# Two-layer network with retention heads, causal convolution and routed experts

A Trainium2 kernel in raw Bass, and a series of changes to it. Each change is traced through the code, then its result is given.

The kernel takes 512 tokens of width 1024 through four retention heads, a routed mixture of 32 experts, a convolution module of width 31 and a second expert stage. SP streams weights into a six-slot `ring`, GpSimd gathers and scatters token blocks, the Tensor engine does matmuls and transposes into the eight banks of `ps`, and the Scalar and Vector engines empty those banks. The head loop runs `HEADS` times, and the expert loop runs `total` times over blocks of 32 tokens, with `total` read from `cum` at run time. Each engine has its own instruction stream, and only semaphore counts order one engine against another. Buffers such as `oT`, `sg`, `a_e` and `y_e` exist once and are reused in every iteration.

## The inputs

The reference program's inputs, by name, type and shape:

~~~text
x: float32 [1, 512, 1024]
positions: int32 [1, 512]
norm_mix_g: float32 [2, 1024]
norm_ffn_g: float32 [2, 1024]
ret_w_in: float32 [1, 1024, 6144]
ret_head_g: float32 [1, 2048]
ret_w_out: float32 [1, 2048, 1024]
conv_w_pw1: float32 [1, 1024, 2048]
conv_b_pw1: float32 [1, 2048]
conv_w_dw: float32 [1, 31, 1024]
conv_b_dw: float32 [1, 1024]
conv_ln_g: float32 [1, 1024]
conv_ln_b: float32 [1, 1024]
conv_w_pw2: float32 [1, 1024, 1024]
conv_b_pw2: float32 [1, 1024]
moe_w_rg: float32 [2, 1024, 4]
moe_b_rg: float32 [2, 4]
moe_w_re: float32 [2, 1024, 32]
moe_b_re: float32 [2, 32]
moe_w_gate: float32 [2, 32, 1024, 512]
moe_w_up: float32 [2, 32, 1024, 512]
moe_w_down: float32 [2, 32, 512, 1024]
final_norm_g: float32 [1024]
~~~

## The kernel

This version passes the check below. Parts that the changes do not touch are left out, as marked.

~~~python
from contextlib import ExitStack
import numpy as np
import concourse.bass as bass
from concourse import mybir
ALU = mybir.AluOpType
ACT = mybir.ActivationFunctionType
F32 = mybir.dt.float32
I32 = mybir.dt.int32
U32 = mybir.dt.uint32
AX = mybir.AxisListType.X
P = 128
S = 512
D = 1024
NT = S // P
KT = D // P
HEADS, DK, DV = 4, 256, 512
QK, RV = HEADS * DK, HEADS * DV
WIDTH = 31
PAD = WIDTH - 1
NG, NPG = 4, 8
NE = NG * NPG
FF = 512
NL = 2
EPS = 1e-6
BLK = 32
QW = D // 4
NBLK = 64
BIG = 1.0e6
FAR = 1.0e30
SLOT = 4096
NSLOT = 6
C_ID, C_TRI, C_ONE, C_IOTA, C_MOD = 0, 128, 256, 384, 448
C_INV, C_QOFF, C_REV4, C_REV32, C_A, C_TOK = 576, 577, 578, 582, 614, 622
NCONST = 630
G_MIX, G_FFN, G_HEAD, B_PW1, B_DW, LN_G, LN_B, W_DW = 0, 16, 32, 48, 64, 72, 80, 88
NPAR = W_DW + KT * WIDTH
TWO_PI = 6.283185307179586
PI = 3.1415925
ROUND = 12582912.0
TURN = (6.28125, 0.0019350051879882812, 3.0199159819567e-07)
class Link:
    def __init__(self, eng, sem):
        self.eng, self.sem, self.n = eng, sem, 0
    def sent(self, ins):
        ins.then_inc(self.sem, 1)
        self.n = self.n + 1
    def wait(self):
        self.eng.wait_ge(self.sem, self.n)
    def done(self, ins):
        self.sent(ins)
        self.wait()
def program(nc, x_in, pos_in, const_in, decay_in, par_in, w_in, w_out, w_pw1, w_pw2, b_pw2,
            w_router, b_router, w_gate, w_up, w_down, g_final, out):
    with ExitStack() as ctx:
        def sb(name, shape, dt=F32):
            return ctx.enter_context(nc.sbuf_tensor(name, shape, dt))
        def sem(name):
            return ctx.enter_context(nc.semaphore(name))
        def sems(name, n):
            return [sem(f"{name}{i}") for i in range(n)]
        ps = ctx.enter_context(nc.psum_tensor("ps", [P, 8, 512], F32))
# ... lines 62 to 121 left out
        xn_dram = [nc.dram_tensor(f"xn_dram{l}", [4 * S, QW], F32, kind="Internal").ap() for l in range(NL)]
        y_dram = [nc.dram_tensor(f"y_dram{l}", [8 * S, QW], F32, kind="Internal").ap() for l in range(NL)]
# ... lines 124 to 143 left out
        trig_ready = sem("trig_ready")
        qk_mm, v_mm, sc_mm, g_mm, pv_mm, tr_mm, out_mm = (
            sem(n) for n in ("qk_mm", "v_mm", "sc_mm", "g_mm", "pv_mm", "tr_mm", "out_mm"))
        rot_ready, sT_ready, on_ready, x_added = (
            sem(n) for n in ("rot_ready", "sT_ready", "on_ready", "x_added"))
        v_ready, sg_ready, oroot_ready, oT_ready = (
            sem(n) for n in ("v_ready", "sg_ready", "oroot_ready", "oT_ready"))
# ... lines 151 to 156 left out
        def both(name):
            return sems(name, NL)
# ... lines 159 to 161 left out
        scopied = both("scopied")
        gathered, scattered, idx_copied, t1_mm, hgT_ready, gu_mm, silu_ready, act_ready, t2_mm, aT_ready, \
            y_mm, y_ready = (
                both(n) for n in ("gathered", "scattered", "idx_copied", "t1_mm", "hgT_ready", "gu_mm",
                                  "silu_ready", "act_ready", "t2_mm", "aT_ready", "y_mm", "y_ready"))
        after_ret = [128, 64, 64, 64, 0, 0]
        def expert_base(l, s):
            return after_ret[s] + l * (16 * NE // 2 + 16)
# ... lines 170 to 174 left out
        def _(sp):
            def load_columns(s, w, k, lo, n, at=0):
                dst = ring[:, s, 0:k * SLOT // k].rearrange("p (k c) -> p k c", k=k)[:, :, at:at + n]
                sp.dma_start(dst, w[:, bass.ds(lo, n)].rearrange("(k p) c -> p k c", p=P)) \
                    .then_inc(slot_loaded[s], 16)
            def load_rows(s, w, lo, n):
                k = n // P
                dst = ring[:, s, :].rearrange("p (k c) -> p k c", k=k)
                sp.dma_start(dst, w[bass.ds(lo, n), :].rearrange("(k p) c -> p k c", p=P)) \
                    .then_inc(slot_loaded[s], 16)
            def load_head_qk(h):
                load_columns(0, w_in, KT, h * DK, DK)
                load_columns(0, w_in, KT, h * DK + QK, DK, at=DK)
# ... lines 188 to 198 left out
            with sp.Fori(1, HEADS) as h:
# ... lines 200 to 204 left out
                load_columns(2, w_in, KT, h * DV + (2 * QK + RV), DV)
                sp.wait_ge(out_mm, 8 * h)
                load_rows(3, w_out, h * DV, DV)
            sp.wait_ge(qk_mm, 4 * HEADS)
# ... lines 209 to 212 left out
            load_rows(2, w_up[0, 1], 0, D)
            sp.wait_ge(out_mm, 8 * HEADS)
            load_rows(3, w_down[0, 1], 0, FF)
            for l in range(NL):
# ... lines 217 to 225 left out
                with sp.Fori(1, NE // 2) as pair:
                    for odd in range(2):
# ... lines 228 to 232 left out
                        load_rows(s_up, up_l, e * D, D)
                        sp.wait_ge(y_mm[l], upto)
                        load_rows(s_down, down_l, e * FF, FF)
                total = sp.value_load(cum[0:1, NE:NE + 1], min_val=NE, max_val=NBLK - 1)
                last = sp.value_load(cum[0:1, NE - 1:NE], min_val=1, max_val=NBLK - 1)
                if l == 0:
                    sp.wait_ge(gu_mm[l], last)
                    load_columns(pw1_slot[0], w_pw1, KT, 0, 512)
                    load_columns(pw1_slot[2], w_pw1, KT, 1024, 512)
                    sp.wait_ge(y_mm[l], last)
                    load_columns(pw1_slot[1], w_pw1, KT, 512, 512)
                    sp.wait_ge(gu_mm[l], total)
                    load_columns(pw1_slot[3], w_pw1, KT, 1536, 512)
                    load_columns(pw2_slot[0], w_pw2, KT, 0, 512)
                    sp.wait_ge(y_mm[l], total)
                    load_columns(pw2_slot[1], w_pw2, KT, 512, 512)
                sp.wait_ge(scattered[l], 16 * total)
                for i in range(NT):
                    sp.dma_start(ytile[i], y_dram[l].rearrange("(t r) c -> t (r c)", r=8)[i * P:(i + 1) * P, :]) \
# ... lines 252 to 268 left out
        def _(pool):
            pool.dma_start(area_b[:, 0:S].bitcast(I32), pos_in.partition_broadcast(P)).then_inc(pos_loaded, 16)
            pool.dma_start(par[:, :], par_in).then_inc(par_loaded, 16)
            pool.dma_start(wr[:, :, :, :], w_router).then_inc(par_loaded, 16)
            pool.dma_start(rows[0:1, 0:D], b_pw2).then_inc(par_loaded, 16)
            pool.dma_start(rows[0:1, D:D + NL * (NG + NE)], b_router).then_inc(par_loaded, 16)
            pool.memset(hg[:, :], 0.0).then_inc(pool_link, 1)
            pool.wait_ge(pool_link, 1)
            gather_bound, scatter_bound = pool.to_reg(4 * S - 1), pool.to_reg(8 * S - 1)
            for l in range(NL):
                def gather(t):
                    pool.tensor_copy(idx_g[:, :], idx[:, 1, bass.ds(t, 1)]).then_inc(idx_copied[l], 1)
                    pool.wait_ge(idx_copied[l], 1 + t)
                    pool.nop(nofuse=True)
                    pool.indirect_dma_start(
                        hg[:, :], None, xn_dram[l], bass.IndirectOffsetOnAxis(ap=idx_g[:, :].bitcast(U32), axis=0),
                        bounds_check=gather_bound, oob_is_err=False).then_inc(gathered[l], 16)
                def scatter(t):
                    pool.tensor_copy(idx_s[:, :], idx[:, 0, bass.ds(t, 1)]).then_inc(scopied[l], 1)
                    pool.wait_ge(scopied[l], 1 + t)
                    pool.wait_ge(y_ready[l], 1 + t)
                    pool.nop(nofuse=True)
                    pool.indirect_dma_start(
                        y_dram[l], bass.IndirectOffsetOnAxis(ap=idx_s[:, :].bitcast(U32), axis=0), y_e[:, :], None,
                        bounds_check=scatter_bound, oob_is_err=False).then_inc(scattered[l], 16)
                pool.wait_ge(idx_ready[l], 1)
                pool.wait_ge(xn_stored[l], 16)
                total = pool.value_load(cum[0:1, NE:NE + 1], min_val=NE, max_val=NBLK - 1)
                gather(0)
                pool.wait_ge(t1_mm[l], 1)
                gather(1)
                with pool.Fori(0, total) as t:
                    pool.wait_ge(t1_mm[l], t + 2)
                    gather(t + 2)
                    scatter(t)
                    pool.wait_ge(scattered[l], 16 * t + 16)
        @block.scalar
        def _(act):
            link = Link(act, act_link)
            def norm_roots(n, x_ready):
                for i in range(NT):
                    x_ready(i)
                    link.done(nc.scalar.activation(xn[:, i, :], x[:, i, :], ACT.Square, accum_out=ss[:, i:i + 1]))
                    nc.scalar.activation(rt[:, i:i + 1], ss[:, i:i + 1], ACT.Sqrt, bias=eps,
                                         scale=1.0 / D).then_inc(root_ready, 1)
            def norm_turned(n, gain):
                for k in range(0, KT, 2):
                    act.wait_ge(hT_mm, KT * n + k + 1)
                    nc.scalar.activation(hT[:, k, :], ps[:, k, :], ACT.Copy,
                                         scale=par[:, gain + k:gain + k + 1]).then_inc(hT_even, 1)
            def expert_blocks(l):
                act.wait_ge(exp_arg[l], 1)
                nc.scalar.activation(small[:, 48:64], small[:, 48:64], ACT.Exp).then_inc(exp_ready[l], 1)
                act.wait_ge(exp_arg[l], 2)
                nc.scalar.activation(small[:, 48:52], small[:, 48:52], ACT.Exp).then_inc(exp_ready[l], 1)
                act.wait_ge(cum_ready[l], 1)
                total = act.value_load(cum[0:1, NE:NE + 1], min_val=NE, max_val=NBLK - 1)
                with act.Fori(0, total) as t:
                    act.wait_ge(gu_mm[l], t + 1)
                    nc.scalar.activation(sg_e[:, :], ps[:, 2, 0:P], ACT.Silu).then_inc(silu_ready[l], 1)
                    act.wait_ge(t2_mm[l], t + 1)
                    nc.scalar.copy(aT_e[:, :], ps[:, 3, 0:P]).then_inc(aT_ready[l], 1)
                    act.wait_ge(y_mm[l], t + 1)
                    nc.scalar.copy(y_e[:, :], ps[:, 4, 0:QW]).then_inc(y_ready[l], 1)
                    act.wait_ge(scattered[l], 16 * t + 16)
            act.wait_ge(const_loaded, 16)
            act.wait_ge(par_loaded, 64)
            act.wait_ge(pad_zero, 1)
            norm_roots(0, lambda i: act.wait_ge(x_loaded[i], 16))
            norm_turned(0, G_MIX)
            act.wait_ge(trig_arg, 1)
            nc.scalar.activation(trig[:, :, :], trig[:, :, :], ACT.Sin).then_inc(trig_ready, 1)
            with act.Fori(0, HEADS) as h:
                for i in range(NT):
                    act.wait_ge(v_mm, 4 * h + (i + 1))
                    nc.scalar.copy(v[:, i, :], ps[:, 4 + i, :]).then_inc(v_ready, 1)
                for i in range(NT):
                    act.wait_ge(g_mm, 4 * h + (i + 1))
                    nc.scalar.activation(sg[:, i, :], ps[:, i, :], ACT.Silu).then_inc(sg_ready, 1)
                for i in range(NT):
                    act.wait_ge(pv_mm, 4 * h + (i + 1))
                    nc.scalar.activation(oT[:, i, :], ps[:, 4 + i, :], ACT.Square,
                                         accum_out=ss[:, i:i + 1]).then_inc(act_head, 1)
                    act.wait_ge(act_head, 4 * h + (i + 1))
                    nc.scalar.activation(rt[:, i:i + 1], ss[:, i:i + 1], ACT.Sqrt, bias=eps,
                                         scale=1.0 / DV).then_inc(oroot_ready, 1)
                for f in range(NT):
                    act.wait_ge(tr_mm, 4 * h + (f + 1))
                    nc.scalar.activation(oT[:, f, :], ps[:, f, :], ACT.Copy,
                                         scale=par[:, bass.ds(4 * h + (G_HEAD + f), 1)]).then_inc(oT_ready, 1)
                act.wait_ge(out_mm, 8 * h + 8)
            norm_roots(1, lambda i: act.wait_ge(x_added, 8 * (HEADS - 1) + 2 * (i + 1) if i < 2 else 8 * HEADS))
            norm_turned(1, G_FFN)
            expert_blocks(0)
            norm_roots(2, lambda i: act.wait_ge(combined, i + 1))
            norm_turned(2, G_MIX + KT)
            for c in range(KT):
                act.wait_ge(pw1_mm, 2 * c + 2)
                if c >= 2:
                    act.wait_ge(u_ready, c - 1)
                nc.scalar.activation(sig[:, c % 2, :], ps[:, 2 * (c % 4) + 1, :], ACT.Sigmoid,
                                     bias=par[:, B_PW1 + KT + c:B_PW1 + KT + c + 1]).then_inc(sig_ready, 1)
            for i in range(NT):
                act.wait_ge(lnroot_ready, 2 * i + 1)
                nc.scalar.activation(rt[:, i:i + 1], mv[:, 2 * i + 1:2 * i + 2], ACT.Sqrt,
                                     bias=eps).then_inc(lnscale_ready, 1)
                act.wait_ge(lnroot_ready, 2 * i + 2)
                nc.scalar.activation(xn[:, i, :], ps[:, 2 * i:2 * i + 2, :].rearrange("p b s -> p (b s)"),
                                     ACT.Identity, bias=ss[:, i:i + 1], scale=rstd[:, i:i + 1]) \
                    .then_inc(zn_ready, 1)
            for k in range(KT):
                act.wait_ge(ztb_mm, k + 1)
                nc.scalar.activation(hT[:, k, :], ps[:, k, :], ACT.Silu, bias=par[:, LN_B + k:LN_B + k + 1],
                                     scale=par[:, LN_G + k:LN_G + k + 1]).then_inc(zh_ready, 1)
            norm_roots(3, lambda i: act.wait_ge(x2_added, NT + i + 1))
            norm_turned(3, G_FFN + KT)
            expert_blocks(1)
            norm_roots(4, lambda i: act.wait_ge(combined, NT + i + 1))
        @block.tensor
        def _(pe):
            def turn_norm(n):
                for k in range(KT):
                    for i in range(NT):
                        if k == 0:
                            pe.wait_ge(xn_ready, 4 * n + i + 1)
                        last = nc.tensor.transpose(ps[:, k, i * P:(i + 1) * P], xn[:, i, k * P:(k + 1) * P], ident)
                    last.then_inc(hT_mm, 1)
            def wait_norm(n):
                pe.wait_ge(hT_even, 4 * (n + 1))
                pe.wait_ge(hT_odd, 4 * (n + 1))
            def route(l):
                for i in range(NT):
                    at = ps[:, 0, i * 64:i * 64 + NG + NE]
                    for k in range(KT):
                        nc.tensor.matmul(at, hT[:, k, i * P:(i + 1) * P], wr[:, l, k, :], start=(k == 0), stop=False)
                    last = nc.tensor.matmul(at, const[0:1, C_ONE:C_ONE + P],
                                            rows[0:1, D + l * (NG + NE):D + (l + 1) * (NG + NE)],
                                            start=False, stop=True)
                last.then_inc(logit_mm[l], 1)
                pe.wait_ge(onehot_ready[l], 1)
                nc.tensor.matmul(ps[:, 5, 0:8 * NE], tri, onehot[:, :], start=True, stop=False)
                nc.tensor.matmul(ps[:, 5, 0:8 * NE], ones, before[:, 0:8 * NE], start=False, stop=True)
                nc.tensor.matmul(ps[:, 6, 0:NE], ones, before[:, 8 * NE:9 * NE], start=True, stop=True) \
                    .then_inc(rank_mm[l], 1)
                pe.wait_ge(spread_ready[l], 1)
                for j in range(8):
                    last = nc.tensor.matmul(ps[:, 7, 0:P], slot_hot[:, j, :], block_hot[:, j, :],
                                            start=(j == 0), stop=(j == 7))
                last.then_inc(idx_mm[l], 1)
            def turn_block(l, t):
                pe.wait_ge(gathered[l], 16 * t + 16)
                for c in range(2):
                    last = nc.tensor.transpose(ps[:, 1, c * P:(c + 1) * P], hg[:, c * P:(c + 1) * P], ident)
                last.then_inc(t1_mm[l], 1)
            def one_block(l, t, pair, s_gate, s_up, s_down):
                gate_up = ring[:, s_gate:s_gate + 2, :].rearrange("p w (k f) -> p w k f", k=KT)
                down = ring[:, s_down, :].rearrange("p (k d) -> p k d", k=4)
                pe.wait_ge(hgT_ready[l], t + 1)
                for s in (s_gate, s_up):
                    pe.wait_ge(slot_loaded[s], 16 * pair + (expert_base(l, s) + 16))
                for k in range(KT):
                    for g in range(4):
                        last = nc.tensor.matmul(ps[32 * g:32 * g + 32, 2, 0:256], hgT[:, k, :],
                                                gate_up[:, :, k, g * P:(g + 1) * P],
                                                start=(k == 0), stop=(k == KT - 1), tile_position=(0, 32 * g))
                last.then_inc(gu_mm[l], 1)
                turn_block(l, t + 1)
                pe.wait_ge(act_ready[l], t + 1)
                nc.tensor.transpose(ps[:, 3, 0:P], a_e[:, :], ident).then_inc(t2_mm[l], 1)
                pe.wait_ge(aT_ready[l], t + 1)
                pe.wait_ge(slot_loaded[s_down], 16 * pair + (expert_base(l, s_down) + 16))
                for k in range(4):
                    for g in range(4):
                        last = nc.tensor.matmul(ps[32 * g:32 * g + 32, 4, 0:256], aT_e[:, k * BLK:(k + 1) * BLK],
                                                down[:, k, g * 256:(g + 1) * 256],
                                                start=(k == 0), stop=(k == 3), tile_position=(0, 32 * g))
                last.then_inc(y_mm[l], 1)
            def experts(l):
                turn_block(l, 0)
                with pe.Fori(0, NE // 2) as pair:
                    for odd in range(2):
                        slots = slots_of[odd]
                        first = pe.value_load(cum[0:1, bass.ds(2 * pair + odd, 1)], min_val=0, max_val=NBLK - 2)
                        after = pe.value_load(cum[0:1, bass.ds(2 * pair + (odd + 1), 1)], min_val=1, max_val=NBLK - 1)
                        with pe.Fori(first, after) as t:
                            one_block(l, t, pair, *slots)
            pe.wait_ge(const_loaded, 16)
            turn_norm(0)
            wait_norm(0)
            with pe.Fori(0, HEADS) as h:
                pe.wait_ge(slot_loaded[0], 32 * h + 32)
                for m in range(4):
                    for k in range(KT):
                        last = nc.tensor.matmul(ps[:, m, :], ring[:, 0, k * 512 + m * P:k * 512 + (m + 1) * P],
                                                hT[:, k, :], start=(k == 0), stop=(k == KT - 1))
                    last.then_inc(qk_mm, 1)
                pe.wait_ge(slot_loaded[1], 16 * h + 16)
                for i in range(NT):
                    for k in range(KT):
                        last = nc.tensor.matmul(ps[:, 4 + i, :], hT[:, k, i * P:(i + 1) * P],
                                                ring[:, 1, k * 512:(k + 1) * 512], start=(k == 0), stop=(k == KT - 1))
                    last.then_inc(v_mm, 1)
                pe.wait_ge(rot_ready, 4 * h + 4)
                for j in range(NT):
                    pe.wait_ge(v_ready, 4 * h + (j + 1))
                    for d in range(2):
                        last = nc.tensor.matmul(ps[:, 4 + j, 0:S - j * P], kT[:, d, j * P:(j + 1) * P],
                                                qT[:, d, j * P:S], start=(d == 0), stop=(d == 1))
                    last.then_inc(sc_mm, 1)
                pe.wait_ge(slot_loaded[2], 16 * h + 16)
                for i in range(NT):
                    for k in range(KT):
                        last = nc.tensor.matmul(ps[:, i, :], hT[:, k, i * P:(i + 1) * P],
                                                ring[:, 2, k * 512:(k + 1) * 512], start=(k == 0), stop=(k == KT - 1))
                    last.then_inc(g_mm, 1)
                pe.wait_ge(sT_ready, 4 * h + 4)
                for i in range(NT):
                    for j in range(i + 1):
                        last = nc.tensor.matmul(ps[:, 4 + i, :], sT[:, j, i * P:(i + 1) * P], v[:, j, :],
                                                start=(j == 0), stop=(j == i))
                    last.then_inc(pv_mm, 1)
                pe.wait_ge(on_ready, 4 * h + 4)
                for f in range(NT):
                    for i in range(NT):
                        last = nc.tensor.transpose(ps[:, f, i * P:(i + 1) * P], sg[:, i, f * P:(f + 1) * P], ident)
                    last.then_inc(tr_mm, 1)
                pe.wait_ge(slot_loaded[3], 16 * h + 16)
                pe.wait_ge(oT_ready, 4 * h + 4)
                for m in range(8):
                    i, n = m // 2, m % 2
                    for f in range(4):
                        last = nc.tensor.matmul(ps[:, m, :], oT[:, f, i * P:(i + 1) * P],
                                                ring[:, 3, f * D + n * 512:f * D + (n + 1) * 512],
                                                start=(f == 0), stop=(f == 3))
                    last.then_inc(out_mm, 1)
                pe.wait_ge(x_added, 8 * h + 8)
            turn_norm(1)
            wait_norm(1)
            route(0)
            experts(0)
            turn_norm(2)
            wait_norm(2)
            for c in range(KT):
                for half in range(2):
                    chunk = 2 * half + c // 4
                    s = pw1_slot[chunk]
                    if c % 4 == 0:
                        pe.wait_ge(slot_loaded[s], expert_base(1, s))
                    bank = 2 * (c % 4) + half
                    if c >= 4 and half == 0:
                        pe.wait_ge(u_ready, c - 3)
                    for k in range(KT):
                        at = k * 512 + (c % 4) * P
                        last = nc.tensor.matmul(ps[:, bank, :], ring[:, s, at:at + P], hT[:, k, :],
                                                start=(k == 0), stop=(k == KT - 1))
                    last.then_inc(pw1_mm, 1)
            pe.wait_ge(u_ready, KT)
            for c in range(KT):
                pe.wait_ge(z_ready, c + 1)
                for i in range(NT):
                    last = nc.tensor.transpose(ps[:, 2 * i + c // 4, (c % 4) * P:(c % 4 + 1) * P],
                                               z[:, c, i * P:(i + 1) * P], ident)
            last.then_inc(zt_mm, 1)
# ... lines 532 to 552 left out
        def _(dve):
            link = Link(dve, dve_link)
            V = nc.vector
            def scale_norm(n):
                for i in range(NT):
                    dve.wait_ge(root_ready, 4 * n + i + 1)
                    link.done(V.reciprocal(rstd[:, i:i + 1], rt[:, i:i + 1]))
                    if n < 4:
                        V.tensor_scalar(xn[:, i, :], x[:, i, :], rstd[:, i:i + 1], None, ALU.mult) \
                            .then_inc(xn_ready, 1)
                    else:
                        V.scalar_tensor_tensor(out=xn[:, i, :], in0=x[:, i, :], scalar=rstd[:, i:i + 1],
                                               in1=gfin[:, :], op0=ALU.mult, op1=ALU.mult).then_inc(xn_ready, 1)
            def turned_norm(n, gain):
                for k in range(1, KT, 2):
                    dve.wait_ge(hT_mm, KT * n + k + 1)
                    V.tensor_scalar(hT[:, k, :], ps[:, k, :], par[:, gain + k:gain + k + 1], None, ALU.mult) \
                        .then_inc(hT_odd, 1)
            def first_max(l, scores, best, rev, n, oh):
                shape = [P, NT, n]
                link.done(V.tensor_tensor(eq[:, :, 0:n], scores, best.unsqueeze(2).to_broadcast(shape), ALU.is_equal))
                link.done(V.tensor_tensor(eq[:, :, 0:n], eq[:, :, 0:n], rev.unsqueeze(1).to_broadcast(shape), ALU.mult))
                link.done(V.tensor_reduce(pick[:, :], eq[:, :, 0:n], AX, ALU.max))
                link.done(V.tensor_tensor(oh, eq[:, :, 0:n], pick[:, :].unsqueeze(2).to_broadcast(shape), ALU.is_equal))
# ... lines 577 to 640 left out
                link.done(V.tensor_tensor(block_hot[:, :, NBLK:2 * NBLK], block_hot[:, :, 0:NBLK],
                                          const[:, C_TOK:C_TOK + 8].unsqueeze(2).to_broadcast([P, 8, NBLK]), ALU.mult))
                V.tensor_tensor(block_hot[:, :, 0:NBLK], block_hot[:, :, 0:NBLK],
                                const[:, C_A:C_A + 8].unsqueeze(2).to_broadcast([P, 8, NBLK]), ALU.mult) \
                    .then_inc(spread_ready[l], 1)
                dve.wait_ge(idx_mm[l], 1)
                dve.wait_ge(spread_ready[l], 1)
                table = work[:, 0:4, :].rearrange("p j e -> p (j e)")
                link.done(V.tensor_scalar(table, ps[:, 7, 0:P], 0.0, BIG, ALU.is_equal, ALU.mult))
                link.done(V.tensor_tensor(table, table, ps[:, 7, 0:P], ALU.add))
                V.tensor_scalar(idx[:, :, 0:NBLK], table.rearrange("p (a b) -> p a b", a=2), 4.0, const[:, C_QOFF:C_QOFF + 1],
                                ALU.mult, ALU.add).then_inc(idx_ready[l], 1)
            def turned_block(l, t, gain):
                for c in range(2):
                    ins = V.tensor_tensor(
                        hgT[:, :, :].rearrange("p (q c) s -> p c q s", c=2)[:, c],
                        ps[:, 1, c * P:(c + 1) * P].rearrange("p (q s) -> p q s", q=4),
                        par[:, gain:gain + KT].rearrange("p (q c) -> p c q", c=2)[:, c].unsqueeze(2)
                        .to_broadcast([P, 4, BLK]), ALU.mult)
                ins.then_inc(hgT_ready[l], 1)
            def expert_blocks(l):
                gain = G_FFN + KT * l
                total = dve.value_load(cum[0:1, NE:NE + 1], min_val=NE, max_val=NBLK - 1)
                dve.wait_ge(t1_mm[l], 1)
                turned_block(l, 0, gain)
                with dve.Fori(0, total) as t:
                    dve.wait_ge(silu_ready[l], t + 1)
                    V.tensor_tensor(a_e[:, :], sg_e[:, :], ps[:, 2, P:2 * P], ALU.mult).then_inc(act_ready[l], 1)
                    dve.wait_ge(t1_mm[l], t + 2)
                    dve.wait_ge(gu_mm[l], t + 1)
                    turned_block(l, t + 1, gain)
            def combine(l):
                for i in range(NT):
                    dve.wait_ge(y_loaded[l][i], 16)
                    for k in range(2):
                        ins = V.scalar_tensor_tensor(out=x[:, i, :], in0=ytile[i][:, k * D:(k + 1) * D],
                                                     scalar=wts[:, k, i:i + 1], in1=x[:, i, :],
                                                     op0=ALU.mult, op1=ALU.add)
                        if k == 0:
                            link.done(ins)
                    ins.then_inc(combined, 1)
            V.memset(small[:, 0:4], EPS).then_inc(pad_zero, 1)
            link.done(V.memset(cum[:, 0:1], 0))
            link.done(V.memset(idx[:, :, NBLK:NBLK + 1], int(4 * BIG)))
            dve.wait_ge(const_loaded, 16)
            dve.wait_ge(pos_loaded, 16)
            ang, turns, low, wrap = (tmp[:, n, :] for n in range(4))
            sin, cos = trig[:, 0, :], trig[:, 1, :]
            link.done(V.tensor_copy(ang, area_b[:, 0:S].bitcast(I32)))
            link.done(V.tensor_scalar(ang, ang, const[:, C_INV:C_INV + 1], None, ALU.mult))
            link.done(V.tensor_scalar(turns, ang, 1.0 / TWO_PI, ROUND, ALU.mult, ALU.add))
            link.done(V.tensor_scalar(turns, turns, ROUND, None, ALU.subtract))
            for part in TURN:
                link.done(V.scalar_tensor_tensor(out=ang, in0=turns, scalar=-part, in1=ang, op0=ALU.mult, op1=ALU.add))
            link.done(V.tensor_scalar(low, ang, TWO_PI / 4, None, ALU.add))
            link.done(V.tensor_scalar(wrap, low, PI, -TWO_PI, ALU.is_gt, ALU.mult))
            link.done(V.tensor_tensor(low, low, wrap, ALU.add))
            link.done(V.tensor_scalar(sin, ang, PI, -PI, ALU.min, ALU.max))
            V.tensor_scalar(cos, low, PI, -PI, ALU.min, ALU.max).then_inc(trig_arg, 1)
            dve.wait_ge(par_loaded, 64)
            scale_norm(0)
            turned_norm(0, G_MIX)
            dve.wait_ge(trig_ready, 1)
            dve.wait_ge(decay_loaded, 16)
            with dve.Fori(0, HEADS) as h:
                for n, dst in enumerate((qT, kT)):
                    lo, hi = ps[:, 2 * n, :], ps[:, 2 * n + 1, :]
                    dve.wait_ge(qk_mm, 4 * h + (2 * n + 2))
                    if n == 1:
                        dve.wait_ge(rot_ready, 4 * h + 2)
                    V.tensor_tensor(tmp[:, 0, :], lo, cos, ALU.mult)
                    V.tensor_tensor(tmp[:, 1, :], hi, sin, ALU.mult)
                    V.tensor_tensor(tmp[:, 2, :], lo, sin, ALU.mult)
                    V.tensor_tensor(tmp[:, 3, :], hi, cos, ALU.mult).then_inc(dve_head, 1)
                    dve.wait_ge(dve_head, 2 * h + (n + 1))
                    V.tensor_tensor(dst[:, 0, :], tmp[:, 0, :], tmp[:, 1, :], ALU.subtract).then_inc(rot_ready, 1)
                    V.tensor_tensor(dst[:, 1, :], tmp[:, 2, :], tmp[:, 3, :], ALU.add).then_inc(rot_ready, 1)
                for j in range(NT):
                    dve.wait_ge(sc_mm, 4 * h + (j + 1))
                    V.tensor_tensor(sT[:, j, j * P:S], ps[:, 4 + j, 0:S - j * P],
                                    decay[:, bass.ds(h, 1), 0:S - j * P].rearrange("p a s -> p (a s)"),
                                    ALU.mult).then_inc(sT_ready, 1)
                for i in range(NT):
                    dve.wait_ge(oroot_ready, 4 * h + (i + 1))
                    V.reciprocal(rstd[:, i:i + 1], rt[:, i:i + 1]).then_inc(dve_norm, 1)
                    dve.wait_ge(dve_norm, 4 * h + (i + 1))
                    dve.wait_ge(sg_ready, 4 * h + (i + 1))
                    V.scalar_tensor_tensor(out=sg[:, i, :], in0=ps[:, 4 + i, :], scalar=rstd[:, i:i + 1],
                                           in1=sg[:, i, :], op0=ALU.mult, op1=ALU.mult).then_inc(on_ready, 1)
                for m in range(8):
                    i, n = m // 2, m % 2
                    dve.wait_ge(out_mm, 8 * h + (m + 1))
                    V.tensor_tensor(x[:, i, n * 512:(n + 1) * 512], x[:, i, n * 512:(n + 1) * 512], ps[:, m, :],
                                    ALU.add).then_inc(x_added, 1)
            dve.wait_ge(x_added, 8 * HEADS)
            scale_norm(1)
            turned_norm(1, G_FFN)
            route(0)
            expert_blocks(0)
            combine(0)
            scale_norm(2)
            turned_norm(2, G_MIX + KT)
            link.done(V.memset(uT[:, :, 0:PAD], 0.0))
            for pair in range(KT // 2):
                for c in (2 * pair, 2 * pair + 1):
                    dve.wait_ge(sig_ready, c + 1)
                    V.scalar_tensor_tensor(out=uT[:, c, PAD:PAD + S], in0=ps[:, 2 * (c % 4), :],
                                           scalar=par[:, B_PW1 + c:B_PW1 + c + 1], in1=sig[:, c % 2, :],
                                           op0=ALU.add, op1=ALU.mult).then_inc(u_ready, 1)
                dve.wait_ge(u_ready, 2 * pair + 2)
                for k in range(WIDTH):
                    for c in (2 * pair, 2 * pair + 1):
                        tap = par[:, W_DW + c * WIDTH + k:W_DW + c * WIDTH + k + 1]
                        if k == 0:
                            ins = V.tensor_scalar(z[:, c, :], uT[:, c, 0:S], tap, par[:, B_DW + c:B_DW + c + 1],
                                                  ALU.mult, ALU.add)
                        else:
                            dve.wait_ge(dve_conv, 2 * (pair * (WIDTH - 1) + k - 1) + c % 2 + 1)
                            ins = V.scalar_tensor_tensor(out=z[:, c, :], in0=uT[:, c, k:k + S], scalar=tap,
                                                         in1=z[:, c, :], op0=ALU.mult, op1=ALU.add)
# ... lines 761 to 784 left out
_NAMES = ("x_in", "pos_in", "const_in", "decay_in", "par_in", "w_in", "w_out", "w_pw1", "w_pw2", "b_pw2",
# ... lines 786 to 807 left out
def kernel(**inputs):
# ... lines 809 to 812 left out
    def columns(w):
        return w.reshape(-1, P).T
# ... lines 815 to 829 left out
    aps = [nc.dram_tensor(n, arrays[n].shape, mybir.dt.from_np(arrays[n].dtype), kind="ExternalInput").ap()
           for n in _NAMES]
    out = nc.dram_tensor("out", (S, D), F32, kind="ExternalOutput").ap()
# ... lines 833 to 836 left out
~~~

## The check

Each version is built for the chip and then run in the instruction-level simulator with its race detector on. The run must end, and the outputs must be finite and agree with the reference within bounds. A version can fail by a data race (a PSUM bank conflict among them), a semaphore race, a deadlock, NaN or inf, wrong values, a read of memory that it has not written, or a refusal by the build. The simulator fills memory that was never written with NaN and refuses most reads of bytes that still belong to an earlier tile.

## Change 1, to the kernel above

~~~diff
--- before.py
+++ after.py
@@ -300,8 +300,8 @@
                 with pool.Fori(0, total) as t:
                     pool.wait_ge(t1_mm[l], t + 2)
                     gather(t + 2)
+                    pool.wait_ge(scattered[l], 16 * t)
                     scatter(t)
-                    pool.wait_ge(scattered[l], 16 * t + 16)
         @block.scalar
         def _(act):
             link = Link(act, act_link)
~~~

The wait on `scattered` in the GpSimd block loop moves from after `scatter(t)`, at `16 * t + 16`, to before it, at `16 * t`. Two things are to be checked: whether each scatter has finished reading `idx_s` and `y_e` before either is rewritten, and whether the last scatter of a layer, no longer awaited in this loop, is complete before anything depends on it.

GpSimd rewrites `idx_s` with the `pool.tensor_copy` at the head of `scatter(t)`, now behind `pool.wait_ge(scattered[l], 16 * t)`. Each scatter adds 16, so at that count scatters 0 to t - 1 are complete; for t = 0 the count is 0. The Scalar engine writes `y_e`, and its iteration still closes with `act.wait_ge(scattered[l], 16 * t + 16)`, so the copy for block t + 1 follows scatter t. Neither buffer is rewritten while a scatter reads it.

The last scatter, t = total - 1, brings the count to `16 * total`. SP loads `ytile` from `y_dram[l]` behind `sp.wait_ge(scattered[l], 16 * total)`, and `combine(l)` waits for `y_loaded[l][i]`. The Scalar engine leaves its block loop at the same count. For layer 1 GpSimd first waits at `pool.wait_ge(idx_ready[l], 1)`, which the Vector engine's stream raises behind `combine(0)`. The rows are complete before they are read, and `idx_s` is free before the next layer.

Verdict: it passes the check.

Result: the version passed the check.

## Change 2, on top of change 1

~~~diff
--- before.py
+++ after.py
@@ -325,12 +325,14 @@
                 total = act.value_load(cum[0:1, NE:NE + 1], min_val=NE, max_val=NBLK - 1)
                 with act.Fori(0, total) as t:
                     act.wait_ge(gu_mm[l], t + 1)
+                    act.wait_ge(act_ready[l], t)
                     nc.scalar.activation(sg_e[:, :], ps[:, 2, 0:P], ACT.Silu).then_inc(silu_ready[l], 1)
                     act.wait_ge(t2_mm[l], t + 1)
+                    act.wait_ge(y_mm[l], t)
                     nc.scalar.copy(aT_e[:, :], ps[:, 3, 0:P]).then_inc(aT_ready[l], 1)
                     act.wait_ge(y_mm[l], t + 1)
+                    act.wait_ge(scattered[l], 16 * t)
                     nc.scalar.copy(y_e[:, :], ps[:, 4, 0:QW]).then_inc(y_ready[l], 1)
-                    act.wait_ge(scattered[l], 16 * t + 16)
             act.wait_ge(const_loaded, 16)
             act.wait_ge(par_loaded, 64)
             act.wait_ge(pad_zero, 1)
@@ -341,22 +343,29 @@
             with act.Fori(0, HEADS) as h:
                 for i in range(NT):
                     act.wait_ge(v_mm, 4 * h + (i + 1))
+                    if i == 0:
+                        act.wait_ge(pv_mm, 4 * h)
                     nc.scalar.copy(v[:, i, :], ps[:, 4 + i, :]).then_inc(v_ready, 1)
                 for i in range(NT):
                     act.wait_ge(g_mm, 4 * h + (i + 1))
+                    if i == 0:
+                        act.wait_ge(tr_mm, 4 * h)
                     nc.scalar.activation(sg[:, i, :], ps[:, i, :], ACT.Silu).then_inc(sg_ready, 1)
                 for i in range(NT):
                     act.wait_ge(pv_mm, 4 * h + (i + 1))
+                    if i == 0:
+                        act.wait_ge(out_mm, 8 * h)
                     nc.scalar.activation(oT[:, i, :], ps[:, 4 + i, :], ACT.Square,
                                          accum_out=ss[:, i:i + 1]).then_inc(act_head, 1)
                     act.wait_ge(act_head, 4 * h + (i + 1))
+                    if i == 0:
+                        act.wait_ge(on_ready, 4 * h)
                     nc.scalar.activation(rt[:, i:i + 1], ss[:, i:i + 1], ACT.Sqrt, bias=eps,
                                          scale=1.0 / DV).then_inc(oroot_ready, 1)
                 for f in range(NT):
                     act.wait_ge(tr_mm, 4 * h + (f + 1))
                     nc.scalar.activation(oT[:, f, :], ps[:, f, :], ACT.Copy,
                                          scale=par[:, bass.ds(4 * h + (G_HEAD + f), 1)]).then_inc(oT_ready, 1)
-                act.wait_ge(out_mm, 8 * h + 8)
             norm_roots(1, lambda i: act.wait_ge(x_added, 8 * (HEADS - 1) + 2 * (i + 1) if i < 2 else 8 * HEADS))
             norm_turned(1, G_FFN)
             expert_blocks(0)
@@ -424,6 +433,7 @@
                 gate_up = ring[:, s_gate:s_gate + 2, :].rearrange("p w (k f) -> p w k f", k=KT)
                 down = ring[:, s_down, :].rearrange("p (k d) -> p k d", k=4)
                 pe.wait_ge(hgT_ready[l], t + 1)
+                pe.wait_ge(act_ready[l], t)
                 for s in (s_gate, s_up):
                     pe.wait_ge(slot_loaded[s], 16 * pair + (expert_base(l, s) + 16))
                 for k in range(KT):
@@ -501,7 +511,6 @@
                                                 ring[:, 3, f * D + n * 512:f * D + (n + 1) * 512],
                                                 start=(f == 0), stop=(f == 3))
                     last.then_inc(out_mm, 1)
-                pe.wait_ge(x_added, 8 * h + 8)
             turn_norm(1)
             wait_norm(1)
             route(0)
@@ -665,6 +674,7 @@
                 turned_block(l, 0, gain)
                 with dve.Fori(0, total) as t:
                     dve.wait_ge(silu_ready[l], t + 1)
+                    dve.wait_ge(t2_mm[l], t)
                     V.tensor_tensor(a_e[:, :], sg_e[:, :], ps[:, 2, P:2 * P], ALU.mult).then_inc(act_ready[l], 1)
                     dve.wait_ge(t1_mm[l], t + 2)
                     dve.wait_ge(gu_mm[l], t + 1)
@@ -706,8 +716,9 @@
                 for n, dst in enumerate((qT, kT)):
                     lo, hi = ps[:, 2 * n, :], ps[:, 2 * n + 1, :]
                     dve.wait_ge(qk_mm, 4 * h + (2 * n + 2))
-                    if n == 1:
-                        dve.wait_ge(rot_ready, 4 * h + 2)
+                    if n == 0:
+                        dve.wait_ge(sc_mm, 4 * h)
+                    dve.wait_ge(rot_ready, 4 * h + 2 * n)
                     V.tensor_tensor(tmp[:, 0, :], lo, cos, ALU.mult)
                     V.tensor_tensor(tmp[:, 1, :], hi, sin, ALU.mult)
                     V.tensor_tensor(tmp[:, 2, :], lo, sin, ALU.mult)
@@ -717,6 +728,8 @@
                     V.tensor_tensor(dst[:, 1, :], tmp[:, 2, :], tmp[:, 3, :], ALU.add).then_inc(rot_ready, 1)
                 for j in range(NT):
                     dve.wait_ge(sc_mm, 4 * h + (j + 1))
+                    if j == 0:
+                        dve.wait_ge(pv_mm, 4 * h)
                     V.tensor_tensor(sT[:, j, j * P:S], ps[:, 4 + j, 0:S - j * P],
                                     decay[:, bass.ds(h, 1), 0:S - j * P].rearrange("p a s -> p (a s)"),
                                     ALU.mult).then_inc(sT_ready, 1)
@@ -730,6 +743,8 @@
                 for m in range(8):
                     i, n = m // 2, m % 2
                     dve.wait_ge(out_mm, 8 * h + (m + 1))
+                    if m == 0:
+                        dve.wait_ge(x_added, 8 * h)
                     V.tensor_tensor(x[:, i, n * 512:(n + 1) * 512], x[:, i, n * 512:(n + 1) * 512], ps[:, m, :],
                                     ALU.add).then_inc(x_added, 1)
             dve.wait_ge(x_added, 8 * HEADS)
~~~

End-of-iteration waits in the head and expert loops are removed, and waits tied to single buffers are placed before several writes on the Scalar, Tensor and Vector engines. Two things are to be checked: whether the y matmuls into `ps` bank 4 come after the previous block's copy into `y_e`, and whether the next head's q and k matmuls into `ps` banks 0 to 3 come after the Vector engine's additions into `x`.

The y matmuls of block t write bank 4 behind `pe.wait_ge(aT_ready[l], t + 1)`. The Scalar engine raises that count with its copy into `aT_e`, which stands in its stream behind block t - 1's copy into `y_e`. The Trainium skill's TensorE page says that ScalarE is strict FIFO, and block t's Silu lies between the two copies. Bank 4 has been read.

In head h the Vector engine reads bank m, for its addition into `x`, after `out_mm` reaches `8 * h + (m + 1)`. The Tensor engine's last wait on the Vector engine in that head is `pe.wait_ge(on_ready, 4 * h + 4)`, ahead of all eight additions.

With `pe.wait_ge(x_added, 8 * h + 8)` gone, it issues its output matmuls and enters head h + 1, where `slot_loaded[0]` counts weight DMAs. The q matmul with m = 0 then writes bank 0 with nothing placing it after the addition that reads bank 0. The Trainium skill's PSUM page calls two engines in one bank and quadrant at once a collision.

Verdict: it fails with a data race.

Result: the version failed with a data race.

~~~text
PsumBankConflict: PSUM bank conflict (core 0): PE WRITE(ps) and the earlier DVE READ(ps) both use PSUM bank 0, partitions 0-31, and nothing orders them: the earlier instruction is DVE instruction #52 and engine PE is only synchronized with DVE instructions through #51. Two engines may not access one 2048-byte PSUM bank within the same 32-partition quadrant at the same time, reads included and whether or not their bytes overlap (here partitions 0-127 on DVE and 0-127 on PE): the bank is one single-ported RAM per partition and the hardware does not arbitrate. On trn2 the NEFF runs to completion and NRT reports TRAINIUM_NC_ERROR_TYPE_PSUM_COLLISION (NRT_EXEC_COMPLETED_WITH_ERR, code 1004), a colliding read can return corrupted data and a colliding Activation or DVE write is mostly dropped; measured for every pairing of a PE write, an Activation read or write and a DVE read or write in one block, clean across quadrants and across banks. Order the two with a semaphore wait, or put them on different banks. (neuron-cc's scheduler fences such pairs, in a pass concourse does not run; Tile serializes the accesses to each PSUM bank.)
[cut]
~~~

## Change 3, to the kernel above

~~~diff
--- before.py
+++ after.py
@@ -665,6 +665,7 @@
                 turned_block(l, 0, gain)
                 with dve.Fori(0, total) as t:
                     dve.wait_ge(silu_ready[l], t + 1)
+                    dve.wait_ge(t2_mm[l], t)
                     V.tensor_tensor(a_e[:, :], sg_e[:, :], ps[:, 2, P:2 * P], ALU.mult).then_inc(act_ready[l], 1)
                     dve.wait_ge(t1_mm[l], t + 2)
                     dve.wait_ge(gu_mm[l], t + 1)
@@ -706,8 +707,9 @@
                 for n, dst in enumerate((qT, kT)):
                     lo, hi = ps[:, 2 * n, :], ps[:, 2 * n + 1, :]
                     dve.wait_ge(qk_mm, 4 * h + (2 * n + 2))
-                    if n == 1:
-                        dve.wait_ge(rot_ready, 4 * h + 2)
+                    if n == 0:
+                        dve.wait_ge(sc_mm, 4 * h)
+                    dve.wait_ge(rot_ready, 4 * h + 2 * n)
                     V.tensor_tensor(tmp[:, 0, :], lo, cos, ALU.mult)
                     V.tensor_tensor(tmp[:, 1, :], hi, sin, ALU.mult)
                     V.tensor_tensor(tmp[:, 2, :], lo, sin, ALU.mult)
~~~

The Vector engine gains a wait on `t2_mm` before it writes `a_e`, and waits on `sc_mm` and `rot_ready` before each head's rotation. Two things are to be checked: whether `t2_mm[l]` can reach `t` without work that this engine issues only after the wait, and whether `sc_mm` and `rot_ready` can reach `4 * h` and `4 * h + 2 * n` from work already issued.

The new wait stands behind `dve.wait_ge(silu_ready[l], t + 1)`. That count comes from the Silu of block t, which waits for `gu_mm[l]` at t + 1, so the Tensor engine has issued the gate and up matmuls of block t. Earlier in its stream lies block t - 1 with the transpose of `a_e`, the t-th increment of `t2_mm[l]`. That transpose needs `act_ready[l]` at t, raised by the Vector engine in iteration t - 1. Nothing behind the wait is required, and at t = 0 it asks for 0.

`sc_mm` rises by 4 per head. In head h - 1 the Vector engine's own loop over j already waited for 4h, at j = 3, so the count is there. `rot_ready` rises by 2 for each n: at n = 0 the 4h increments of earlier heads suffice, and at n = 1 the two from n = 0 make `4 * h + 2`, the count asked before. Those increments were issued earlier on this engine, so neither wait can hang.

Verdict: it passes the check.

Result: the version passed the check.

## Change 4, to the kernel above

~~~diff
--- before.py
+++ after.py
@@ -356,7 +356,6 @@
                     act.wait_ge(tr_mm, 4 * h + (f + 1))
                     nc.scalar.activation(oT[:, f, :], ps[:, f, :], ACT.Copy,
                                          scale=par[:, bass.ds(4 * h + (G_HEAD + f), 1)]).then_inc(oT_ready, 1)
-                act.wait_ge(out_mm, 8 * h + 8)
             norm_roots(1, lambda i: act.wait_ge(x_added, 8 * (HEADS - 1) + 2 * (i + 1) if i < 2 else 8 * HEADS))
             norm_turned(1, G_FFN)
             expert_blocks(0)
@@ -424,6 +423,7 @@
                 gate_up = ring[:, s_gate:s_gate + 2, :].rearrange("p w (k f) -> p w k f", k=KT)
                 down = ring[:, s_down, :].rearrange("p (k d) -> p k d", k=4)
                 pe.wait_ge(hgT_ready[l], t + 1)
+                pe.wait_ge(act_ready[l], t)
                 for s in (s_gate, s_up):
                     pe.wait_ge(slot_loaded[s], 16 * pair + (expert_base(l, s) + 16))
                 for k in range(KT):
~~~

The Scalar engine's wait on `out_mm` at the end of each head is removed, and the Tensor engine gains a wait on `act_ready` before the gate and up matmuls. Two things are to be checked: whether the output matmuls have read `oT` before the next head's Square overwrites it, and whether `act_ready[l]` can reach `t` without work that depends on this block's matmuls.

The Square of head h + 1 writes `oT` behind that head's `pv_mm`. The output matmuls of head h read `oT` and raise `out_mm` to 8h + 8. The Vector engine's eighth addition waits for that count, and the Tensor engine closes head h with `pe.wait_ge(x_added, 8 * h + 8)`. It therefore begins head h + 1, pv matmuls included, after all eight additions. The chain from `out_mm` through `x_added` to `pv_mm` puts the reads of `oT` before the Square. `v` and `sg` wait for `v_mm` and `g_mm` of head h + 1, which lie behind the same `x_added`.

Block t's new wait asks for t increments of `act_ready[l]`. In block t - 1 the Tensor engine already waited for that count at `pe.wait_ge(act_ready[l], t + 1)`, ahead of the `a_e` transpose. Block numbers run on between experts, because `after` of one and `first` of the next read the same entry of `cum`; block 0 asks for 0. No work of block t is needed to pass it.

Verdict: it passes the check.

Result: the version passed the check.

## Change 5, on top of change 3

~~~diff
--- before.py
+++ after.py
@@ -300,8 +300,8 @@
                 with pool.Fori(0, total) as t:
                     pool.wait_ge(t1_mm[l], t + 2)
                     gather(t + 2)
+                    pool.wait_ge(scattered[l], 16 * t)
                     scatter(t)
-                    pool.wait_ge(scattered[l], 16 * t + 16)
         @block.scalar
         def _(act):
             link = Link(act, act_link)
@@ -325,12 +325,14 @@
                 total = act.value_load(cum[0:1, NE:NE + 1], min_val=NE, max_val=NBLK - 1)
                 with act.Fori(0, total) as t:
                     act.wait_ge(gu_mm[l], t + 1)
+                    act.wait_ge(act_ready[l], t)
                     nc.scalar.activation(sg_e[:, :], ps[:, 2, 0:P], ACT.Silu).then_inc(silu_ready[l], 1)
                     act.wait_ge(t2_mm[l], t + 1)
+                    act.wait_ge(y_mm[l], t)
                     nc.scalar.copy(aT_e[:, :], ps[:, 3, 0:P]).then_inc(aT_ready[l], 1)
                     act.wait_ge(y_mm[l], t + 1)
+                    act.wait_ge(scattered[l], 16 * t)
                     nc.scalar.copy(y_e[:, :], ps[:, 4, 0:QW]).then_inc(y_ready[l], 1)
-                    act.wait_ge(scattered[l], 16 * t + 16)
             act.wait_ge(const_loaded, 16)
             act.wait_ge(par_loaded, 64)
             act.wait_ge(pad_zero, 1)
@@ -341,22 +343,29 @@
             with act.Fori(0, HEADS) as h:
                 for i in range(NT):
                     act.wait_ge(v_mm, 4 * h + (i + 1))
+                    if i == 0:
+                        act.wait_ge(pv_mm, 4 * h)
                     nc.scalar.copy(v[:, i, :], ps[:, 4 + i, :]).then_inc(v_ready, 1)
                 for i in range(NT):
                     act.wait_ge(g_mm, 4 * h + (i + 1))
+                    if i == 0:
+                        act.wait_ge(tr_mm, 4 * h)
                     nc.scalar.activation(sg[:, i, :], ps[:, i, :], ACT.Silu).then_inc(sg_ready, 1)
                 for i in range(NT):
                     act.wait_ge(pv_mm, 4 * h + (i + 1))
+                    if i == 0:
+                        act.wait_ge(out_mm, 8 * h)
                     nc.scalar.activation(oT[:, i, :], ps[:, 4 + i, :], ACT.Square,
                                          accum_out=ss[:, i:i + 1]).then_inc(act_head, 1)
                     act.wait_ge(act_head, 4 * h + (i + 1))
+                    if i == 0:
+                        act.wait_ge(on_ready, 4 * h)
                     nc.scalar.activation(rt[:, i:i + 1], ss[:, i:i + 1], ACT.Sqrt, bias=eps,
                                          scale=1.0 / DV).then_inc(oroot_ready, 1)
                 for f in range(NT):
                     act.wait_ge(tr_mm, 4 * h + (f + 1))
                     nc.scalar.activation(oT[:, f, :], ps[:, f, :], ACT.Copy,
                                          scale=par[:, bass.ds(4 * h + (G_HEAD + f), 1)]).then_inc(oT_ready, 1)
-                act.wait_ge(out_mm, 8 * h + 8)
             norm_roots(1, lambda i: act.wait_ge(x_added, 8 * (HEADS - 1) + 2 * (i + 1) if i < 2 else 8 * HEADS))
             norm_turned(1, G_FFN)
             expert_blocks(0)
@@ -424,6 +433,7 @@
                 gate_up = ring[:, s_gate:s_gate + 2, :].rearrange("p w (k f) -> p w k f", k=KT)
                 down = ring[:, s_down, :].rearrange("p (k d) -> p k d", k=4)
                 pe.wait_ge(hgT_ready[l], t + 1)
+                pe.wait_ge(act_ready[l], t)
                 for s in (s_gate, s_up):
                     pe.wait_ge(slot_loaded[s], 16 * pair + (expert_base(l, s) + 16))
                 for k in range(KT):
@@ -436,6 +446,7 @@
                 pe.wait_ge(act_ready[l], t + 1)
                 nc.tensor.transpose(ps[:, 3, 0:P], a_e[:, :], ident).then_inc(t2_mm[l], 1)
                 pe.wait_ge(aT_ready[l], t + 1)
+                pe.wait_ge(y_ready[l], t)
                 pe.wait_ge(slot_loaded[s_down], 16 * pair + (expert_base(l, s_down) + 16))
                 for k in range(4):
                     for g in range(4):
@@ -457,6 +468,7 @@
             wait_norm(0)
             with pe.Fori(0, HEADS) as h:
                 pe.wait_ge(slot_loaded[0], 32 * h + 32)
+                pe.wait_ge(x_added, 8 * h)
                 for m in range(4):
                     for k in range(KT):
                         last = nc.tensor.matmul(ps[:, m, :], ring[:, 0, k * 512 + m * P:k * 512 + (m + 1) * P],
@@ -501,7 +513,6 @@
                                                 ring[:, 3, f * D + n * 512:f * D + (n + 1) * 512],
                                                 start=(f == 0), stop=(f == 3))
                     last.then_inc(out_mm, 1)
-                pe.wait_ge(x_added, 8 * h + 8)
             turn_norm(1)
             wait_norm(1)
             route(0)
@@ -719,6 +730,8 @@
                     V.tensor_tensor(dst[:, 1, :], tmp[:, 2, :], tmp[:, 3, :], ALU.add).then_inc(rot_ready, 1)
                 for j in range(NT):
                     dve.wait_ge(sc_mm, 4 * h + (j + 1))
+                    if j == 0:
+                        dve.wait_ge(pv_mm, 4 * h)
                     V.tensor_tensor(sT[:, j, j * P:S], ps[:, 4 + j, 0:S - j * P],
                                     decay[:, bass.ds(h, 1), 0:S - j * P].rearrange("p a s -> p (a s)"),
                                     ALU.mult).then_inc(sT_ready, 1)
@@ -732,6 +745,8 @@
                 for m in range(8):
                     i, n = m // 2, m % 2
                     dve.wait_ge(out_mm, 8 * h + (m + 1))
+                    if m == 0:
+                        dve.wait_ge(x_added, 8 * h)
                     V.tensor_tensor(x[:, i, n * 512:(n + 1) * 512], x[:, i, n * 512:(n + 1) * 512], ps[:, m, :],
                                     ALU.add).then_inc(x_added, 1)
             dve.wait_ge(x_added, 8 * HEADS)
~~~

End-of-iteration waits in the head and expert loops are replaced by waits placed before individual writes, including `x_added` before the q and k matmuls and `y_ready` before the y matmuls. Two things are to be checked: whether every `ps` bank has been read before the next head or block writes it, and whether every SBUF buffer reused across iterations, such as `oT`, `sg` and `y_e`, has been read before its rewrite.

`pe.wait_ge(x_added, 8 * h)` covers the eight additions of every earlier head, hence the reads of banks 0 to 7. After the last head, `turn_norm(1)` waits for `xn_ready`, which the Vector engine raises behind `dve.wait_ge(x_added, 8 * HEADS)`. Inside a head, scores follow `v_ready`, g matmuls `rot_ready`, pv matmuls `sT_ready`, transposes `on_ready`, output matmuls `on_ready` and `oT_ready`; each is raised by or behind the banks' last reader. In block t, bank 1 waits for `hgT_ready` at t + 1, bank 2 for `act_ready` at t, bank 3 for block t - 1's `aT_ready`, bank 4 for `y_ready` at t. Every bank is read first.

In head h, `qT` and `kT` wait for `sc_mm` at 4h, `tmp` for `rot_ready` at `4 * h + 2 * n`, `v` and `sT` for `pv_mm` at 4h, `sg` for `tr_mm` at 4h, `oT` for `out_mm` at 8h, `rt` for `on_ready` at 4h. In block t, `sg_e` waits for `act_ready` at t, `a_e` for `t2_mm` at t, `aT_e` for `y_mm` at t, `y_e` and `idx_s` for `scattered` at 16t. Between layers, SP's `16 * total` precedes `y_loaded`, `combined` and the Scalar engine's `norm_roots(2, ...)`, so `y_e` is free.

Verdict: it passes the check.

Result: the version passed the check.

## Change 6, on top of change 5

~~~diff
--- before.py
+++ after.py
@@ -300,8 +300,8 @@
                 with pool.Fori(0, total) as t:
                     pool.wait_ge(t1_mm[l], t + 2)
                     gather(t + 2)
-                    pool.wait_ge(scattered[l], 16 * t)
                     scatter(t)
+                    pool.wait_ge(scattered[l], 16 * t + 16)
         @block.scalar
         def _(act):
             link = Link(act, act_link)
@@ -358,8 +358,6 @@
                     nc.scalar.activation(oT[:, i, :], ps[:, 4 + i, :], ACT.Square,
                                          accum_out=ss[:, i:i + 1]).then_inc(act_head, 1)
                     act.wait_ge(act_head, 4 * h + (i + 1))
-                    if i == 0:
-                        act.wait_ge(on_ready, 4 * h)
                     nc.scalar.activation(rt[:, i:i + 1], ss[:, i:i + 1], ACT.Sqrt, bias=eps,
                                          scale=1.0 / DV).then_inc(oroot_ready, 1)
                 for f in range(NT):
@@ -446,7 +444,6 @@
                 pe.wait_ge(act_ready[l], t + 1)
                 nc.tensor.transpose(ps[:, 3, 0:P], a_e[:, :], ident).then_inc(t2_mm[l], 1)
                 pe.wait_ge(aT_ready[l], t + 1)
-                pe.wait_ge(y_ready[l], t)
                 pe.wait_ge(slot_loaded[s_down], 16 * pair + (expert_base(l, s_down) + 16))
                 for k in range(4):
                     for g in range(4):
@@ -468,7 +465,6 @@
             wait_norm(0)
             with pe.Fori(0, HEADS) as h:
                 pe.wait_ge(slot_loaded[0], 32 * h + 32)
-                pe.wait_ge(x_added, 8 * h)
                 for m in range(4):
                     for k in range(KT):
                         last = nc.tensor.matmul(ps[:, m, :], ring[:, 0, k * 512 + m * P:k * 512 + (m + 1) * P],
@@ -513,6 +509,7 @@
                                                 ring[:, 3, f * D + n * 512:f * D + (n + 1) * 512],
                                                 start=(f == 0), stop=(f == 3))
                     last.then_inc(out_mm, 1)
+                pe.wait_ge(x_added, 8 * h + 8)
             turn_norm(1)
             wait_norm(1)
             route(0)
@@ -676,7 +673,6 @@
                 turned_block(l, 0, gain)
                 with dve.Fori(0, total) as t:
                     dve.wait_ge(silu_ready[l], t + 1)
-                    dve.wait_ge(t2_mm[l], t)
                     V.tensor_tensor(a_e[:, :], sg_e[:, :], ps[:, 2, P:2 * P], ALU.mult).then_inc(act_ready[l], 1)
                     dve.wait_ge(t1_mm[l], t + 2)
                     dve.wait_ge(gu_mm[l], t + 1)
@@ -718,9 +714,8 @@
                 for n, dst in enumerate((qT, kT)):
                     lo, hi = ps[:, 2 * n, :], ps[:, 2 * n + 1, :]
                     dve.wait_ge(qk_mm, 4 * h + (2 * n + 2))
-                    if n == 0:
-                        dve.wait_ge(sc_mm, 4 * h)
-                    dve.wait_ge(rot_ready, 4 * h + 2 * n)
+                    if n == 1:
+                        dve.wait_ge(rot_ready, 4 * h + 2)
                     V.tensor_tensor(tmp[:, 0, :], lo, cos, ALU.mult)
                     V.tensor_tensor(tmp[:, 1, :], hi, sin, ALU.mult)
                     V.tensor_tensor(tmp[:, 2, :], lo, sin, ALU.mult)
~~~

Waits on `y_ready`, `t2_mm`, `sc_mm`, `on_ready` and the first `rot_ready` are removed, while those on `scattered` in the GpSimd loop and `x_added` on the Tensor engine return to the iteration's end. Two things are to be checked: whether the y matmuls write `ps` bank 4 only after the previous block's copy into `y_e`, and whether `a_e` is rewritten only after the Tensor engine has transposed it.

In block t the y matmuls stand behind `pe.wait_ge(aT_ready[l], t + 1)`. The copy that raises this count is queued on the Scalar engine behind block t - 1's `nc.scalar.copy(y_e[:, :], ps[:, 4, 0:QW])` and block t's Silu. The Trainium skill's TensorE page states that ScalarE is strict FIFO, so block t - 1's result has left bank 4 when the count is reached.

The Vector engine writes `a_e` for block t behind `silu_ready[l]` at t + 1. That Silu waited for `gu_mm[l]` at t + 1, raised by block t's gate and up matmuls. Before them, in block t - 1, the Tensor engine waited for `aT_ready[l]` at t, raised by a copy that had waited for `t2_mm[l]` at t. The transpose has read `a_e`.

Elsewhere, the Vector engine itself waited for `sc_mm` at 4h in head h - 1, and the Tensor engine passed `rot_ready` and `on_ready` at 4h before head h. Those counts cover `qT`, `kT`, `tmp` and `rt`.

Verdict: it passes the check.

Result: the version passed the check.

## Change 7, on top of change 5

~~~diff
--- before.py
+++ after.py
@@ -348,13 +348,9 @@
                     nc.scalar.copy(v[:, i, :], ps[:, 4 + i, :]).then_inc(v_ready, 1)
                 for i in range(NT):
                     act.wait_ge(g_mm, 4 * h + (i + 1))
-                    if i == 0:
-                        act.wait_ge(tr_mm, 4 * h)
                     nc.scalar.activation(sg[:, i, :], ps[:, i, :], ACT.Silu).then_inc(sg_ready, 1)
                 for i in range(NT):
                     act.wait_ge(pv_mm, 4 * h + (i + 1))
-                    if i == 0:
-                        act.wait_ge(out_mm, 8 * h)
                     nc.scalar.activation(oT[:, i, :], ps[:, 4 + i, :], ACT.Square,
                                          accum_out=ss[:, i:i + 1]).then_inc(act_head, 1)
                     act.wait_ge(act_head, 4 * h + (i + 1))
@@ -513,6 +509,7 @@
                                                 ring[:, 3, f * D + n * 512:f * D + (n + 1) * 512],
                                                 start=(f == 0), stop=(f == 3))
                     last.then_inc(out_mm, 1)
+                pe.wait_ge(x_added, 8 * h + 8)
             turn_norm(1)
             wait_norm(1)
             route(0)
~~~

The Scalar engine's waits on `tr_mm` before writing `sg` and on `out_mm` before writing `oT` are removed, and the Tensor engine gains a wait on `x_added` at the end of each head. Two things are to be checked: whether the previous head's transposes have read `sg` before Silu overwrites it, and whether the previous head's output matmuls have read `oT` before Square overwrites it.

The Silu of head h writes `sg`, whose last earlier readers are the transposes of head h - 1, counted four per head in `tr_mm`. In head h - 1 the Scalar engine's copies into `oT` each waited at `act.wait_ge(tr_mm, 4 * h + (f + 1))`; with that head's index and f = 3 the count is 4h, the value of the removed wait. The Scalar engine passed it before head h began, and head 0 asked for 0. The transposes have read `sg`.

The Square of head h writes `oT` behind `pv_mm` at `4 * h + (i + 1)`. The output matmuls of head h - 1 bring `out_mm` to 8h, the eighth addition waits for that and brings `x_added` to 8h, and the Tensor engine enters head h behind that count. Its pv matmuls come later still, so the reads of `oT` are complete. The added wait asks for 8h + 8 after eight `out_mm` increments are issued, and the additions need no later matmul, so it is always met.

Verdict: it passes the check.

Result: the version passed the check.
